# A change to a kernel

A Trainium2 kernel in raw Bass. Each change is traced through the code before it is run; then its result is given, and at the end why.

## The inputs

From the reference program:

~~~python
D_MODEL = 1024
BATCH = 1
SEQ = 256
DEPTH = 2
PLE_DIM = 256
N_NORMS = 6
EPS = 1e-6
D_RNN = 1024
N_RNN_BLOCKS = 16
RNN_BLOCK = D_RNN // N_RNN_BLOCKS
CONV_WIDTH = 4
LRU_C = 8.0
N_DIFF_HEADS = 8
DIFF_HEAD_DIM = 64
DIFF_V_DIM = 2 * DIFF_HEAD_DIM
D_QK = N_DIFF_HEADS * 2 * DIFF_HEAD_DIM
D_ATTN = N_DIFF_HEADS * DIFF_V_DIM
ROPE_THETA = 10000.0
Q_BLOCK = 128
D_FF = 3584
N_EXPERTS = 8
TOP_K = 2
N_DENSE_LAYERS = (DEPTH + 1) // 2
N_MOE_LAYERS = DEPTH // 2
D_IN = 2 * D_RNN + 2 * D_QK + D_ATTN + 2 * D_MODEL
SPLIT_POINTS = (D_RNN, 2 * D_RNN, 2 * D_RNN + D_QK, 2 * D_RNN + 2 * D_QK,
                2 * D_RNN + 2 * D_QK + D_ATTN, 2 * D_RNN + 2 * D_QK + D_ATTN + D_MODEL)
kernel_name = 'hybrid_rglru_diffattn_moe_block'
~~~

The reference program's inputs, by name, type and shape:

~~~text
x: float32 [1, 256, 1024]
p: float32 [2, 1, 256, 256]
positions: int32 [1, 256]
norm_g: float32 [2, 6, 1024]
w_in: float32 [2, 1024, 7168]
conv_w: float32 [2, 4, 1024]
conv_b: float32 [2, 1024]
lru_wa: float32 [2, 16, 64, 64]
lru_ba: float32 [2, 1024]
lru_wx: float32 [2, 16, 64, 64]
lru_bx: float32 [2, 1024]
lru_lam: float32 [2, 1024]
diff_lambda: float32 [2, 4, 64]
subln_g: float32 [2, 128]
w_proj_a: float32 [2, 1024, 1024]
w_proj_b: float32 [2, 1024, 1024]
w_out: float32 [2, 1024, 1024]
ffn_w_gate: float32 [1, 1024, 3584]
ffn_w_up: float32 [1, 1024, 3584]
ffn_w_down: float32 [1, 3584, 1024]
router_w: float32 [1, 1024, 8]
moe_w_gate: float32 [1, 8, 1024, 3584]
moe_w_up: float32 [1, 8, 1024, 3584]
moe_w_down: float32 [1, 8, 3584, 1024]
ple_w_proj: float32 [2, 256, 1024]
ple_w_gate: float32 [2, 1024, 1024]
~~~

## The kernel

This version passes the check below. Parts that the changes do not touch are left out, as marked.

~~~python
import math
from contextlib import ExitStack
import numpy as np
import concourse.bass as bass
from concourse import mybir
ALU = mybir.AluOpType
ACT = mybir.ActivationFunctionType
AX = mybir.AxisListType
F32 = mybir.dt.float32
F32R = mybir.dt.float32r
I32 = mybir.dt.int32
P = 128
D = 1024
SEQ = 256
DEPTH = 2
KT = D // P
BLK = SEQ // P
PLE = 256
PKT = PLE // P
N_NORMS = 6
EPS = 1e-6
HEADS = 8
HD = 64
D_FF = 3584
FT = D_FF // P
EXPERTS = 8
NEG = -1e30
TOKENS = P
MAX_EXTRA = 3
MAX_JOBS = EXPERTS + MAX_EXTRA
CH = 2048
RAW = 6
HC = CH // 2
SPL = 3
MIX = 40
GU = 28
FFN = 42
PP0 = MIX
FFN0 = PP0 + 1
GATE0 = FFN0 + FFN
BASE = (0, GATE0 + 4)
PLEP1 = BASE[1] + MIX
# ... lines 43 to 49 stand in the diff
LANE = 256
MOVING, HELD = 192, 0
assert FFN % RAW == 0 and FFN % SPL == 0
def bass_hybrid_rglru_diffattn_moe(nc, x, p, positions, norm_g, w_in, conv_w, conv_b, lru_wa, lru_ba, lru_wx,
                                   lru_bx, lru_lam, diff_lambda, subln_g, w_proj_a, w_proj_b, w_out, ffn_w_gate,
                                   ffn_w_up, ffn_w_down, router_w, moe_w_gate, moe_w_up, moe_w_down, ple_w_proj,
                                   ple_w_gate, inv_freq, out):
    ctx = ExitStack()
    with ctx:
        base0 = 16512
        cursor = [base0]
        def at(name, off, shape, dt=F32):
            return nc.alloc_sbuf_tensor_at(name, shape, dt, offset=off)
        def keep(name, shape, dt=F32):
            off = cursor[0]
            size = 4 * int(np.prod(shape[1:]))
            cursor[0] = off + (size + 31) // 32 * 32
            return at(name, off, shape, dt)
        raw = [keep(f"raw{i}", [P, CH]) for i in range(RAW)]
        first = cursor[0]
        whi = [keep(f"whi{i}", [P, CH], F32R) for i in range(SPL)]
        wlo = [keep(f"wlo{i}", [P, CH], F32R) for i in range(SPL)]
        X = keep("X", [P, BLK, D])
        PF = keep("PF", [P, DEPTH, PKT, SEQ])
        IDENT = keep("IDENT", [P, P])
        SGN = keep("SGN", [P, 1])
        ONES = keep("ONES", [P, P])
        BEFORE = keep("BEFORE", [P, P])
        IOTA = keep("IOTA", [P, P])
        MASK = keep("MASK", [P, SEQ])
        COS = keep("COS", [P, SEQ])
        SIN = keep("SIN", [P, SEQ])
        V1 = keep("V1", [P, 98])
        V2 = keep("V2", [P, P])
        SPLAM = keep("SPLAM", [P, DEPTH * KT])
        GSUB = keep("GSUB", [P, DEPTH])
        NLAM = keep("NLAM", [P, DEPTH])
        EPSC = keep("EPSC", [P, 1])
        RW = keep("RW", [P, KT, EXPERTS])
        SQJ = keep("SQJ", [P, 512])
# ... lines 90 to 103 left out
        KB = 1024
# ... lines 105 to 129 left out
        V = at("V", o_q + 16 * KB, [P, BLK, D])
# ... lines 131 to 146 left out
        PP = (at("PP0", o_sga, [P, BLK, D]), at("PP1", o_q + 16 * KB, [P, BLK, D]))
        PHI = at("PHI", o_rt + 12 * KB, [P, PKT, SEQ], F32R)
        PLO = at("PLO", o_rt + 14 * KB, [P, PKT, SEQ], F32R)
        GROW = (at("GROW0", o_q, [P, D]), at("GROW1", a1 + 56 * KB, [P, D]), at("GROW2", o_q + 8 * KB, [P, D]),
                at("GROW3", o_q, [P, D]), at("GROW4", a0 + 12 * KB, [P, D]), at("GROW5", o_q + 8 * KB, [P, D]))
        ZG = (at("ZG0", o_q + 4 * KB, [P, D]), at("ZG1", a1 + 60 * KB, [P, D]), at("ZG2", o_q + 12 * KB, [P, D]),
              at("ZG3", o_q + 4 * KB, [P, D]), at("ZG4", a0 + 52 * KB, [P, D]), at("ZG5", o_q + 12 * KB, [P, D]))
        ZGB = {2: at("ZGB2", o_q + 16 * KB, [P, D]), 5: at("ZGB5", o_sga, [P, D])}
        SQR = (at("SQR0", o_q + 20 * KB, [P, 256]), at("SQR1", o_sga + 4 * KB, [P, 256]))
        Z = (at("Z0", o_q, [P, BLK, D]), at("Z1", a0 + 16 * KB, [P, BLK, D]))
        HF = at("HF", o_rt, [P, KT, SEQ])
        HROW = at("HROW", o_rt + 8 * KB, [P, D])
        HTOK = at("HTOK", o_gel, [P, BLK, D])
        HTH = at("HTH", a0, [P, BLK, D], F32R)
        HTL = at("HTL", a0 + 8 * KB, [P, BLK, D], F32R)
        XGH = at("XGH", a1, [P, KT, TOKENS], F32R)
        XGL = at("XGL", a1 + 4 * KB, [P, KT, TOKENS], F32R)
# ... lines 164 to 166 left out
        FACC = at("FACC", o_q, [P, BLK, D])
        FTWO = at("FTWO", a0, [P, BLK, D])
        XROW = at("XROW", a0 + 8 * KB, [P, D])
# ... lines 170 to 173 left out
        S = at("S", o_m + 2 * KB, [P, SEQ])
        JT = at("JT", o_m + 3 * KB, [P, 2 + 2 * BLK, MAX_EXTRA, EXPERTS])
        MA = at("MA", o_q + 8 * KB, [P, 2, 512])
        Y = at("Y", o_m + 4 * KB, [P, D])
# ... lines 178 to 206 left out
        h_rows = nc.dram_tensor("h_rows", (SEQ, D), F32, kind="Internal").ap()
        y_rows = nc.dram_tensor("y_rows", (SLOTS + 1, D), F32, kind="Internal").ap()
        lists = nc.dram_tensor("lists", (SLOTS + TOKENS, 2), F32, kind="Internal").ap()
        B = [ctx.enter_context(nc.psum_tensor(f"bank{i}", [P, 512], F32)) for i in range(8)]
# ... lines 211 to 215 left out
        s_pe = sem("s_pe")
# ... lines 217 to 308 left out
        m_s = sem("m_s")
        m_d = sem("m_d")
        m_t0 = sem("m_t0")
        m_g = sem("m_g")
        m_gh = sem("m_gh")
        m_gl = sem("m_gl")
# ... lines 315 to 327 left out
        m_dc = sem("m_dc")
        m_dt = sem("m_dt")
        m_sr = sem("m_sr")
        m_p = sem("m_p")
        m_a = sem("m_a")
        m_t = sem("m_t")
        m_th = sem("m_th")
        m_tl = sem("m_tl")
        s_out = sem("s_out")
        def eva(layer, c):
            return 12 * layer + c - 3
        def evd(layer, c):
            return 24 * layer + (c + 1 if c < 4 else c - 11)
        def by_scalar(c):
            return 4 <= c < 16
        def rows(w):
            return w.rearrange("(k p) n -> p k n", p=P)
        def straight(bank):
            return bank[:, :].rearrange("p (n a) -> p a n", a=2)
        def by_halves(row):
            return row.rearrange("p (a n) -> p a n", a=2)
        def half(h):
            return slice(512 * h, 512 * h + 512)
        def order(n, b, h):
            return 2 * b + h + 1 if n in (1, 4) else 2 * h + b + 1
        def zcount(n, b, h):
            return 4 * n + order(n, b, h)
        def xcount(n, b, h):
            return 4 * n + 2 * b + h + 1
        def pcount(n, b, h):
            return {2: 0, 4: 5, 5: 9}[n] + order(n, b, h)
        def part(q):
            return slice(512 + 256 * q, 768 + 256 * q)
        def hcount(m, b, h):
            return 4 * (m if m < 4 else m - 1) + (2 * h + b + 1 if m in (0, 3) else 2 * b + h + 1)
        def tcount(m, b, h):
            return 4 * m + (2 * h + b + 1 if m == 0 else 2 * b + h + 1)
        block = ctx.enter_context(nc.Block())
        Z_BANK = ((4, 5), (6, 7))
        PP_BANK = ((0, 4), (1, 5))
# ... lines 368 to 374 stand in the diff
                if isinstance(jobs, int) and b + FFN * jobs < RAW:
                    pass
                else:
                    sp.wait_ge(s_lo, 2 * (b - RAW + 1) + 2 * FFN * jobs)
                sp.dma_start(raw[b % RAW][:, :].rearrange("p (k n) -> p k n", k=k), src).then_inc(s_w[b % RAW], 16)
            def mixer(layer):
                b = BASE[layer]
                wi = rows(w_in[layer])
                for c in range(28):
                    if layer == 0 and c == 1:
                        sp.wait_ge(s_ld1, 16 * N_LD1)
                    if layer == 0 and c == 2:
                        sp.dma_start(DL[:, :, :],
                                     diff_lambda.rearrange("l j d -> (l j) d").partition_broadcast(P)).then_inc(s_ld2, 16)
                        sp.dma_start(PT[:, :, :], p.rearrange("l b (k t) d -> t (l b k) d", t=P)).then_inc(s_ld2, 16)
                        sp.dma_start(RW[:, :, :], rows(router_w[0])).then_inc(s_ld2, 16)
                    col = GROUP[c // 4] * D + (c % 4) * 256
                    load(b + c, 0, wi[:, :, col:col + 256], 8)
                for n, w in enumerate((w_proj_a, w_proj_b)):
                    for c in range(4):
                        load(b + 28 + 4 * n + c, 0, rows(w[layer])[:, :, 256 * c:256 * c + 256], 8)
                quarters(b + 36, 0, w_out[layer])
            def quarters(b, jobs, w):
                for c in range(4):
                    kk = 4 * (c % 2)
                    load(b + c, jobs, rows(w)[:, kk:kk + 4, half(c // 2)], 4)
            def embed(b, layer):
                load(b, 0, rows(ple_w_proj[layer]), 2)
# ... lines 403 to 412 stand in the diff
                sp.dma_start(X[:, blk, :], x[0, P * blk:P * blk + P, :]).then_inc(s_ldx[blk], 16)
            sp.dma_start(POSI[:, :], positions.partition_broadcast(P)[:, 0, :]).then_inc(s_ld0, 16)
            sp.dma_start(IFR[:, :], inv_freq).then_inc(s_ld0, 16)
            mixer(0)
            embed(PP0, 0)
            gate, up = rows(ffn_w_gate[0]), rows(ffn_w_up[0])
            for s in range(2):
                load(FFN0 + 2 * s, 0, gate[:, :, 256 * s:256 * s + 256], 8)
                load(FFN0 + 2 * s + 1, 0, up[:, :, 256 * s:256 * s + 256], 8)
            with sp.Fori(0, 2) as it:
                for s in range(2, 8):
                    for n, w in enumerate((gate, up)):
                        b = FFN0 + 2 * s + n
                        sp.wait_ge(s_lo, 2 * (b - RAW + 1) + 24 * it)
                        sp.dma_start(raw[b % RAW][:, :].rearrange("p (k n) -> p k n", k=8),
                                     w[:, :, bass.ds(it * 1536 + 256 * s, 256)]).then_inc(s_w[b % RAW], 16)
            for d in range(14):
                load(FFN0 + GU + d, 0, rows(ffn_w_down[0])[:, 2 * d:2 * d + 2, :], 2)
            quarters(GATE0, 0, ple_w_gate[0])
            mixer(1)
            embed(PLEP1, 1)
            with sp.Fori(0, EXPERTS) as j:
                expert(j, j)
            sp.wait_ge(r_j, 1)
            jobs = sp.value_load(JINFO[0:1, 0:1], min_val=EXPERTS, max_val=MAX_JOBS)
            for extra in range(MAX_EXTRA):
                with sp.If(jobs > EXPERTS + extra):
                    e = sp.value_load(JINFO[0:1, 1 + extra:2 + extra], min_val=0, max_val=EXPERTS - 1)
                    expert(EXPERTS + extra, e)
            quarters(MOE0, jobs, ple_w_gate[1])
            for blk in range(BLK):
                for h in range(2):
                    sp.wait_ge(s_xn, xcount(5, blk, h))
                    sp.dma_start(out[0, P * blk:P * blk + P, half(h)], X[:, blk, half(h)]).then_inc(s_out, 16)
            sp.wait_ge(s_out, 64)
        @block.gpsimd
        def _(pool):
            pool.memset(IDENT[:, :], 0.0).then_inc(s_pool, 1)
            pool.memset(SGN[:, :], 1.0).then_inc(s_sgn, 1)
            pool.memset(ONES[:, :], 1.0).then_inc(s_pool, 1)
# ... lines 453 to 464 left out
            for n, (row, fill) in enumerate(((96, -1.0), (64, 1.0), (32, -1.0))):
# ... lines 466 to 472 left out
            def gates(layer):
                for kind, w in enumerate((lru_wa, lru_wx)):
# ... lines 475 to 497 left out
            pool.wait_ge(s_pe, 2 * (FFN0 + FFN))
            gain_row(GROW[2], 0, 5, s_g)
            pool.wait_ge(s_pe, 2 * (GATE0 + 2))
# ... lines 501 to 515 left out
            pool.dma_start(y_rows[TOKENS * (EXPERTS - 1):SLOTS, :].rearrange("(j s) d -> s j d", s=TOKENS),
                           Y[:, :].unsqueeze(1).to_broadcast([P, MAX_EXTRA + 1, D])).then_inc(m_yd, 16)
# ... lines 518 to 532 left out
            with pool.Fori(0, jobs - 1) as j:
                pool.wait_ge(m_nx, j + 1)
                pool.wait_ge(m_gl, 2 * j + 2)
# ... lines 536 to 542 left out
            pool.wait_ge(m_gl, 2 * jobs)
# ... lines 544 to 548 left out
            for b in range(BLK):
                for c, dst in enumerate((FACC, FTWO)):
# ... lines 551 to 561 left out
        def _(act):
# ... lines 563 to 567 left out
            for s, n in ((m_s, 2), (m_y, 2)):
                act.sem_inc(s, n)
            def load(dst, src, s):
                act.dma_start(dst, src).then_inc(s, 16)
            load(R1[0:96, :], norm_g.rearrange("l n (t p) -> (l n t) p", p=P), s_ld1)
            load(R1[96:98, :], subln_g, s_ld1)
            at_row = 0
            for v in (conv_w.rearrange("l j (t p) -> (l j t) p", p=P), conv_b.rearrange("l (t p) -> (l t) p", p=P),
# ... lines 576 to 578 left out
                load(R2[at_row:at_row + n, :], v, s_ld1)
                at_row += n
            def hi(b, jobs=0, parts=range(2)):
                act.wait_ge(s_w[b % RAW], 16 * (b // RAW + 1) + 16 * (FFN // RAW) * jobs)
                for e in parts:
                    if not (isinstance(jobs, int) and b + FFN * jobs < SPL):
                        act.wait_ge(s_pe, 2 * (b - SPL) + e + 1 + 2 * FFN * jobs)
                    r = slice(HC * e, HC * e + HC)
# ... lines 587 to 596 left out
            def square_z(n, b, h):
                if n in (0, 3):
                    if b == 0:
                        act.wait_ge(s_z, (1 if n == 0 else 8) + h)
                    else:
                        act.wait_ge(s_pe, 2 * (BASE[n // 3] + 36 + 2 * h + 2))
                    square(B[Z_BANK[b][h]][:, :], ssz(b, h), s_zq)
                elif n == 1:
                    if (b, h) == (1, 1):
                        act.wait_ge(s_pe, 2 * (FFN0 + FFN))
# ... lines 607 to 609 left out
                else:
                    act.wait_ge(s_zp, pcount(n, b, h))
                    src = FACC if n == 4 else Z[n // 3]
                    square(src[:, b, part(0) if n != 4 and (b, h) == (1, 1) else half(h)], ssz(b, h), s_zq)
            def root_z(n, b):
# ... lines 615 to 620 left out
                nc.scalar.activation(stat(DZ, b), LAST[:, 0:1] if halved else ssz(b, 1), ACT.Sqrt, bias=stat(BZ, b),
                                     scale=1.0 / D).then_inc(s_zs, 1)
# ... lines 623 to 629 left out
            def root_x(m, b):
                act.wait_ge(s_xb, 2 * m + b + 1)
                act.wait_ge(s_xq, 4 * m + 2 * b + 2)
                nc.scalar.activation(stat(DX, b), ssx(b, 1), ACT.Sqrt, bias=stat(BX, b),
                                     scale=1.0 / D).then_inc(s_xs, 1)
# ... lines 635 to 697 left out
            def mixer(layer):
                b = BASE[layer]
                for c in range(MIX - 4):
# ... lines 701 to 710 left out
                    elif 12 <= c < 16:
# ... lines 712 to 718 left out
                    elif c == 20:
                        act.wait_ge(s_evd, evd(layer, 19))
                        nc.scalar.activation(GEL[:, :, :], GEL[:, :, :], ACT.Gelu_apprx_tanh).then_inc(s_ge, 1)
                    elif c == 22:
# ... lines 723 to 783 left out
            def embed(layer, b, h):
                if (b, h) == (1, 1):
                    act.wait_ge(s_pe, 2 * ((PP0, PLEP1)[layer] + 1))
# ... lines 787 to 789 left out
            def gate_part(layer, jobs, q):
                if q == 0:
                    act.wait_ge(s_zh, layer + 1)
                else:
                    act.wait_ge(s_pe, 2 * ((MOE0 if layer else GATE0) + 4) + 2 * FFN * jobs)
                act.wait_ge(s_rc, 6 * layer + 6)
                nc.scalar.activation(Z[layer][:, 1, part(q)], B[PP_LAST[q]][:, 0:256], ACT.Sigmoid,
                                     scale=stat(RC, 1)).then_inc(s_pg, 1)
            def gate(layer, jobs, b, h):
# ... lines 799 to 801 left out
                else:
                    act.wait_ge(s_pe, 2 * ((MOE0 if layer else GATE0) + 2 * h + 2) + 2 * FFN * jobs)
# ... lines 804 to 831 left out
            def dense(s, b, it):
                for n in range(2):
                    nb = b + n + SPL
                    act.wait_ge(s_w[nb % RAW], 16 * (nb // RAW + 1) + 32 * it)
                    for e in range(2):
                        act.wait_ge(s_pe, 2 * (b + n) + e + 1 + 24 * it)
                        r = slice(HC * e, HC * e + HC)
# ... lines 839 to 851 left out
            for d in range(12):
                if d == 8:
                    table(ACT.Sqrt)
                hi(FFN0 + GU + d + SPL)
# ... lines 856 to 903 left out
            hi(MOE0)
            gained(4, 0, 0, HF, s_hf)
            square_z(3, 1, 1)
            root_z(3, 1)
            gained(4, 0, 1, HF, s_hf)
            square_x(4, 0)
            root_x(4, 0)
            gained(4, 1, 0, HF, s_hf)
            gained(4, 1, 1, HF, s_hf)
            square_x(4, 1)
            root_x(4, 1)
            for b in range(BLK):
                for h in range(2):
                    embed(1, b, h)
            table(ACT.Exp)
            hi(MOE0 + 1)
            for n in range(4):
                if n == 3:
                    act.wait_ge(r_d, 1)
                    nc.scalar.activation(SM[:, 52:54], SM[:, 50:52], ACT.Exp).then_inc(r_e, 1)
                act.wait_ge(r_ht, n + 1)
                nc.scalar.activation(HTH[:, n // 2, half(n % 2)], HTOK[:, n // 2, half(n % 2)],
                                     ACT.Copy).then_inc(r_th, 1)
            for u in range(2):
                act.wait_ge(m_t0, 2 * u + 1)
                nc.scalar.activation(XGH[:, 4 * u:4 * u + 4, :], B[G_BANK[u]][:, :].rearrange("p (t s) -> p t s", t=4),
                                     ACT.Copy).then_inc(m_gh, 1)
            hi(MOE0 + 2)
            act.wait_ge(m_hd, 32)
            act.wait_ge(r_j, 1)
            jobs = act.value_load(JINFO[0:1, 0:1], min_val=EXPERTS, max_val=MAX_JOBS)
            def job(j, last):
                nc.scalar.activation(JUNK[:, :], EPSC[:, :], ACT.Silu)
                for c in range(FFN):
                    if c == FFN - 1:
                        act.wait_ge(s_pe, 2 * (MOE0 + FFN) + 2 * FFN * j)
                        act.wait_ge(m_yd, 16 * j + 32)
                        act.wait_ge(m_nx, j + 1)
                        for h in range(2):
                            nc.scalar.activation(by_halves(Y[:, half(h)]), straight(B[4 + h]), ACT.Copy,
# ... lines 944 to 956 stand in the diff
                    if c in TURN_X:
                        u = TURN_X.index(c)
                        act.wait_ge(m_g, 2 * j + u + 1)
                        nc.scalar.activation(XGH[:, 4 * u:4 * u + 4, :],
                                             B[7][:, :].rearrange("p (t s) -> p t s", t=4), ACT.Copy).then_inc(m_gh, 1)
            with act.Fori(0, jobs - 1) as j:
                job(j, False)
            job(act.value_load(JINFO[0:1, 4:5], min_val=EXPERTS - 1, max_val=MAX_JOBS - 1), True)
            table(ACT.Sqrt)
            square_z(4, 0, 0)
            square_z(4, 0, 1)
            root_z(4, 0)
            hi(MOE0 + 2, jobs, (0,))
            high(5, 0, 0)
            high(5, 0, 1)
            square_z(4, 1, 0)
            square_z(4, 1, 1)
            root_z(4, 1)
            hi(MOE0 + 2, jobs, (1,))
            high(5, 1, 0)
            high(5, 1, 1)
            square_x(5, 0)
            root_x(5, 0)
            square_x(5, 1)
            root_x(5, 1)
            hi(MOE0 + 3, jobs)
            table(ACT.Sigmoid)
            gate(1, jobs, 0, 0)
            square_z(5, 0, 0)
            gate(1, jobs, 1, 0)
            square_z(5, 1, 0)
            gate(1, jobs, 0, 1)
            table(ACT.Sqrt)
            square_z(5, 0, 1)
            root_z(5, 0)
            table(ACT.Sigmoid)
            gate_part(1, jobs, 0)
            square_z(5, 1, 1)
            gate_part(1, jobs, 1)
            table(ACT.Sqrt)
            root_z(5, 1)
        @block.vector
        def _(dve):
# ... lines 1000 to 1014 left out
            def lo_half(b, e, jobs=0):
                dve.wait_ge(s_hi, 2 * b + e + 1 + 2 * FFN * jobs)
                r = slice(HC * e, HC * e + HC)
                v.tensor_tensor(wlo[b % SPL][:, r], raw[b % RAW][:, r], whi[b % SPL][:, r].bitcast(F32),
                                ALU.subtract).then_inc(s_lo, 1)
            for s, n in ((f_g, 2), (f_a, 2), (m_a, 2), (m_tl, 1)):
# ... lines 1021 to 1034 left out
            def bias_z(n, b):
                dve.wait_ge(s_zq, zcount(n, b, 0))
                v.tensor_scalar(stat(BZ, b), ssz(b, 0), 1.0 / D, EPS, ALU.mult, ALU.add).then_inc(s_zb, 1)
            def bias_last(n):
                dve.wait_ge(s_zq, zcount(n, 1, 0))
                link(v.tensor_scalar(stat(BZ, 1), ssz(1, 0), 1.0 / D, EPS, ALU.mult, ALU.add))
                dve.wait_ge(s_zq, zcount(n, 1, 1))
                v.scalar_tensor_tensor(out=stat(BZ, 1), in0=ssz(1, 1), scalar=1.0 / D, in1=stat(BZ, 1), op0=ALU.mult,
                                       op1=ALU.add).then_inc(s_zb, 1)
            def bias_x(m, b):
                dve.wait_ge(s_xq, 4 * m + 2 * b + 1)
                v.tensor_scalar(stat(BX, b), ssx(b, 0), 1.0 / D, EPS, ALU.mult, ALU.add).then_inc(s_xb, 1)
# ... lines 1047 to 1188 left out
            def mixer(layer):
                b = BASE[layer]
                for c in range(MIX - 4):
# ... lines 1192 to 1248 left out
                    if 32 <= c < 36:
                        i = c - 32
                        if c == 35:
                            dve.wait_ge(s_pe, 2 * (b + c + 1))
# ... lines 1253 to 1272 left out
            def embedded_part(layer, q):
                n = 3 * layer + 2
                dve.wait_ge(s_pg, 5 * layer + 4 + q)
                z = Z[layer][:, 1, part(q)]
                ins = v.tensor_tensor(z, z, PP[layer][:, 1, part(q)], ALU.mult)
# ... lines 1278 to 1284 left out
                last_g[1][1] = mark(v.tensor_tensor(ZGB[n][:, part(q)], z, GROW[n][:, part(q)], ALU.mult))
# ... lines 1286 to 1346 left out
            def dense(s, b, it):
                q = (b - FFN0) // 2 % 2
                fs, fa = (t[:, q, :].rearrange("p (t s) -> p t s", t=2) for t in (FS, FA))
                for n in range(2):
                    nb = b + n + SPL
                    for e in range(2):
                        dve.wait_ge(s_hi, 2 * nb + e + 1 + 24 * it)
                        r = slice(HC * e, HC * e + HC)
# ... lines 1355 to 1367 left out
                to = bass.ds(2 * s, 2) if not isinstance(s, int) else slice(2 * s, 2 * s + 2)
# ... lines 1369 to 1374 left out
            for d in range(12):
                lo(FFN0 + GU + d + SPL)
# ... lines 1377 to 1428 left out
            lo(MOE0)
# ... lines 1430 to 1466 left out
            def tokens_rest(n):
                dve.wait_ge(r_th, n + 1)
                r = (slice(None), n // 2, half(n % 2))
# ... lines 1470 to 1481 left out
            selection(slice(0, 1), m_d)
# ... lines 1483 to 1499 left out
            mine, slots, weights, index = JT[:, 0], JT[:, 1:1 + BLK], JT[:, 1 + BLK:1 + 2 * BLK], JT[:, 1 + 2 * BLK]
# ... lines 1501 to 1505 left out
            v.tensor_tensor(index, mine, each(IOTA[:, 0:EXPERTS]), ALU.mult)
# ... lines 1507 to 1511 left out
            v.tensor_reduce(SM[:, 141:141 + MAX_EXTRA], index, AX.X, ALU.add)
# ... lines 1513 to 1515 left out
            v.tensor_copy(JINFO[:, 0:4], SM[:, 140:144]).then_inc(r_j, 1)
            for u in range(2):
                dve.wait_ge(m_t0, 2 * u + 2)
                v.tensor_copy(XGL[:, 4 * u:4 * u + 4, :],
                              B[G_BANK[2 + u]][:, :].rearrange("p (t s) -> p t s", t=4)).then_inc(m_gl, 1)
            def places():
                both = [P, BLK, EXPERTS]
                over_row, row, first, second = (PLACE[:, n] for n in range(4))
                shift = PLACE[:, 4, 0, :]
                expert = IOTA[:, 0:EXPERTS]
                dve.wait_ge(m_no, 3)
                v.tensor_scalar(over_row, JR[:, :, 0:EXPERTS], float(TOKENS), None, ALU.is_ge)
                v.tensor_copy(TW[:, :, 0, 1:2], rt1(W1))
                v.tensor_copy(TW[:, :, 1, 1:2], rt1(W2))
                link(v.tensor_tensor(shift, count, expert, ALU.subtract))
                link(v.tensor_scalar(shift, shift, float(TOKENS), float((EXPERTS - 2) * TOKENS), ALU.mult, ALU.add))
                link(v.tensor_tensor(row, over_row, shift.unsqueeze(1).to_broadcast(both), ALU.mult))
                link(v.tensor_tensor(row, row, JR[:, :, 0:EXPERTS], ALU.add))
                link(v.scalar_tensor_tensor(out=row, in0=expert.unsqueeze(1).to_broadcast(both), scalar=float(TOKENS),
                                            in1=row, op0=ALU.mult, op1=ALU.add))
                v.tensor_tensor(first, row, rt(O1), ALU.mult)
                link(v.tensor_tensor(second, row, rt(O2), ALU.mult))
                v.tensor_reduce(ROWF[:, 0, :, 0:1], first, AX.X, ALU.add)
                v.tensor_scalar(SM[:, 136:137], SM[:, 140:141], float(TOKENS), -float(TOKENS), ALU.mult, ALU.add)
                link(v.tensor_reduce(ROWF[:, 0, :, 1:2], second, AX.X, ALU.add))
                full, kept = ROWF[:, 0, :, :], ROWF[:, 1, :, :]
                v.tensor_copy(RI[:, 0, :, :], full)
                late, rest_ = PLACE[:, 0, :, 0:2], PLACE[:, 0, :, 2:4]
                v.tensor_scalar(late, full, SM[:, 136:137], None, ALU.is_ge)
                link(v.tensor_scalar(rest_, full, -1.0, float(SLOTS), ALU.mult, ALU.add))
                link(v.tensor_tensor(late, late, rest_, ALU.mult))
                link(v.tensor_tensor(kept, full, late, ALU.add))
                v.tensor_copy(RI[:, 1, :, :], kept).then_inc(m_rows, 1)
            lo(MOE0 + 1)
            places()
            dve.wait_ge(r_j, 1)
            jobs = dve.value_load(JINFO[0:1, 0:1], min_val=EXPERTS, max_val=MAX_JOBS)
            with dve.Fori(0, jobs) as j:
                for c in range(FFN):
                    lo(MOE0 + c + SPL - 1, j)
                    if c == LATE:
# ... lines 1557 to 1574 stand in the diff
                    if c in TURN_X:
                        u = TURN_X.index(c)
                        dve.wait_ge(m_gh, 2 * j + 2 + u + 1)
                        v.tensor_tensor(XGL[:, 4 * u:4 * u + 4, :], B[7][:, :].rearrange("p (t s) -> p t s", t=4),
                                        XGH[:, 4 * u:4 * u + 4, :].bitcast(F32), ALU.subtract).then_inc(m_gl, 1)
            dve.wait_ge(m_dt, 1)
            v.tensor_copy(S[:, :], B[7][:, 0:SEQ]).then_inc(m_sr, 1)
            def combined(i):
                dve.wait_ge(m_p, i + 1)
                f = FACC[:, i // 2, half(i % 2)]
                v.tensor_tensor(f, f, B[i][:, :], ALU.add).then_inc(s_zp, 1)
            dve.wait_ge(m_fa, 4)
            combined(0)
            combined(1)
            gain_z(4, 0, 0)
            bias_z(4, 0)
            gain_z(4, 0, 1)
            add_z(4, 0)
            combined(2)
            combined(3)
            rest(5, 0, 0)
            gain_z(4, 1, 0)
            gain_z(4, 1, 1)
            bias_z(4, 1)
            inverse_z(4, 1)
            add_half(4, 1, 0)
            rest(5, 0, 1)
            add_half(4, 1, 1)
            lo_half(MOE0 + 2, 0, jobs)
            rest(5, 1, 0)
            lo_half(MOE0 + 2, 1, jobs)
            rest(5, 1, 1)
            bias_x(5, 0)
            inverse_x(5, 0)
            bias_x(5, 1)
            inverse_x(5, 1)
            lo(MOE0 + 3, jobs)
            embedded(1, 0, 0)
            gain_z(5, 0, 0)
            bias_z(5, 0)
# ... lines 1615 to 1624 left out
        def _(pe):
# ... lines 1626 to 1628 left out
            def three_turned(dst, w, x, sl_w, sl_x, start, stop):
                wh, wl = w[0][sl_w], w[1][sl_w]
                xh, xl = x[0][sl_x], x[1][sl_x]
                for n, (a, b) in enumerate(((xh, wh), (xh, wl), (xl, wh))):
                    ins = mm(dst, a, turns(b), start=start and n == 0, stop=stop and n == 2, skip_group_check=True)
                return ins
            def three(dst, w, x, sl_w, sl_x, weights_stay, start, stop):
# ... lines 1636 to 1638 left out
                for n, (a, b) in enumerate(terms):
                    ins = mm(dst, a, b, start=start and n == 0, stop=stop and n == 2, skip_group_check=True)
                return ins
            A = slice(None)
            def wslot(b):
                return whi[b % SPL], wlo[b % SPL]
            def split(b, e, jobs=0, turns=0):
                pe.wait_ge(s_lo, 2 * b + e + 1 + 2 * FFN * jobs + 24 * turns)
            def chunk8(b, x, bank, ready=None, jobs=0, turns=0):
                for k in range(KT):
                    if k % 4 == 0:
                        split(b, k // 4, jobs, turns)
                    if ready:
                        ready(k)
                    for t in range(2):
                        ins = three(B[bank][:, SEQ * t:SEQ * t + SEQ], wslot(b), x,
                                    (A, slice(256 * k + P * t, 256 * k + P * t + P)), (A, k, A), True,
                                    k == 0 and t == 0, k == KT - 1)
                    if k % 4 == 3:
                        ins.then_inc(s_pe, 1)
            def chunk8_first(b, m, bank, jobs=0):
                out = [B[bank][:, SEQ * t:SEQ * t + SEQ] for t in range(2)]
                for k in range(KT):
                    if k % 4 == 0:
                        split(b, k // 4, jobs)
                    if k % 4 == 0:
                        pe.wait_ge(s_hh, hcount(m, 1, k // 4))
                    for t in range(2):
                        cols = slice(256 * k + P * t, 256 * k + P * t + P)
# ... lines 1668 to 1670 left out
                for k in range(KT):
                    if k % 4 == 0:
                        pe.wait_ge(s_hl, hcount(m, 1, k // 4))
                    for t in range(2):
                        cols = slice(256 * k + P * t, 256 * k + P * t + P)
                        ins = mm(out[t], whi[b % SPL][:, cols], HL[:, k, :], start=False, stop=k == KT - 1,
                                 skip_group_check=True)
                    if k % 4 == 3:
                        ins.then_inc(s_pe, 1)
            def chunk8v(b, x, bank):
                for k in range(KT):
                    if k % 4 == 0:
                        split(b, k // 4)
                    for t in range(BLK):
                        ins = three(B[bank][:, 256 * t:256 * t + 256], wslot(b), x,
                                    (A, slice(256 * k, 256 * k + 256)), (A, k, slice(P * t, P * t + P)), False,
                                    k == 0 and t == 0, k == KT - 1)
                    if k % 4 == 3:
                        ins.then_inc(s_pe, 1)
            def tokens8(b, x, blk, k0, bank, release, ready=None, jobs=0, middle=None):
                for k in range(4):
                    if k % 2 == 0:
                        split(b, k // 2, jobs)
                    if ready:
                        ready(k0 + k)
                    ins = three(B[bank][:, :], wslot(b), x, (A, half(k)), (A, k0 + k, slice(P * blk, P * blk + P)),
                                False, k0 + k == 0, k0 + k == KT - 1)
                    if release and k % 2 == 1:
                        ins.then_inc(s_pe, 1)
# ... lines 1700 to 1702 left out
            def tokens8_first(b, m, blk, h, bank, release, jobs, middle=None):
                x = slice(P * blk, P * blk + P)
                pe.wait_ge(s_hh, hcount(m, blk, h))
                for k in range(4):
                    if k % 2 == 0:
                        split(b, k // 2, jobs)
# ... lines 1709 to 1715 left out
                for k in range(4):
                    ins = mm(B[bank][:, :], HL[:, 4 * h + k, x], whi[b % SPL][:, half(k)], start=False,
                             stop=h == 1 and k == 3, skip_group_check=True)
                    if release and k % 2 == 1:
                        ins.then_inc(s_pe, 1)
# ... lines 1721 to 1772 left out
            def scores(layer, h):
# ... lines 1774 to 1778 left out
                for m in range(2):
                    r = slice(HD * m, HD * m + HD)
                    mm(B[4 + m][:, 0:P], Q[r, h, 0:P], K[r, h, 0:P], start=True, stop=True)
                for m in range(2):
                    r = slice(HD * m, HD * m + HD)
                    ins = mm(B[4 + m][:, P:P + SEQ], Q[r, h, P:SEQ], K[r, h, :], start=True, stop=True)
                ins.then_inc(s_sc, 1)
            def turn(layer, h):
# ... lines 1787 to 1791 left out
                for i, c in enumerate((0, SEQ, SEQ + P)):
                    ins = nc.tensor.transpose(B[6][:, P * i:P * i + P], sc[:, c:c + P], IDENT[:, :])
                ins.then_inc(s_wt, 1)
            def values(layer, h):
# ... lines 1796 to 1801 left out
                c = slice(P * h, P * h + P)
# ... lines 1803 to 1818 left out
            def mixer(layer):
                b = BASE[layer]
                for c in range(MIX - 4):
# ... lines 1822 to 1829 left out
                    elif c < 28:
                        if c == 1:
                            chunk8(b + c, (HH, HL), bank, lambda k: inverse_row(3 * layer, 3) if k == 4 else None)
                        elif c:
# ... lines 1834 to 1836 left out
                    elif c < 32:
# ... lines 1838 to 1879 left out
            def embed(layer):
                b = (PP0, PLEP1)[layer]
                pe.wait_ge(s_pl, layer + 1)
                for blk in range(BLK):
                    for h in range(2):
                        last = (blk, h) == (1, 1)
                        for k in range(PKT):
                            split(b, k)
                            ins = three(B[PP_BANK[blk][h]][:, :], wslot(b), (PHI, PLO),
                                        (A, slice(D * k + 512 * h, D * k + 512 * h + 512)),
                                        (A, k, slice(P * blk, P * blk + P)), False, k == 0, k == PKT - 1)
                            if last:
                                ins.then_inc(s_pe, 1)
# ... lines 1893 to 1901 left out
            def embed_gates(b, jobs, layer):
# ... lines 1903 to 1910 left out
                for q in range(2):
                    if q:
                        pe.wait_ge(s_pg, 5 * layer + 1)
                    for k in range(KT):
                        if k % 2 == 0:
                            split(b + 2 + k // 4, k % 4 // 2, jobs)
                        ins = three(B[PP_LAST[q]][:, 0:256], wslot(b + 2 + k // 4), (HH, HL),
                                    (A, slice(512 * (k % 4) + 256 * q, 512 * (k % 4) + 256 * q + 256)),
                                    (A, k, slice(P, 2 * P)), False, k == 0, k == KT - 1)
                        if q and k % 2 == 1:
                            ins.then_inc(s_pe, 1)
# ... lines 1922 to 1926 left out
            def dense(s, b, it):
                q = (b - FFN0) // 2 % 2
                for n in range(2):
# ... lines 1930 to 1934 left out
                    elif isinstance(s, int) and s == 0:
# ... lines 1936 to 1944 left out
            def down(d, k, blk, h):
                b = FFN0 + GU + d
                split(b, k)
                return three(B[Z_BANK[blk][h]][:, :], wslot(b), (FH, FL),
                             (A, slice(D * k + 512 * h, D * k + 512 * h + 512)),
                             (A, 2 * d + k, slice(P * blk, P * blk + P)), False, d == 0 and k == 0, d == 13 and k == 1)
            pe.wait_ge(s_pp, 4)
            for d in range(12):
                pe.wait_ge(f_l, d + 1)
                for k in range(2):
# ... lines 1955 to 1957 left out
                    ins.then_inc(s_pe, 1)
            pe.wait_ge(f_l, 14)
            for blk in range(BLK):
                for h in range(2):
                    for d in (12, 13):
                        for k in range(2):
                            ins = down(d, k, blk, h)
                            if (blk, h) == (1, 1):
                                ins.then_inc(s_pe, 1)
# ... lines 1967 to 1977 left out
            turn_x(3, 1, 1)
            idle_work(4, 2)
            mixer(1)
            merge_out(1)
            embed(1)
            logits(1)
            def ranks():
                pe.wait_ge(r_sel, 1)
                sel = (SELR[:, 0, :], SELR[:, 1, :])
                mm(B[6][:, 0:8], BEFR[:, :], sel[0], start=True, stop=True)
                mm(B[6][:, 8:16], ONER[:, :], sel[0], start=True, stop=False)
                mm(B[6][:, 8:16], BEFR[:, :], sel[1], start=False, stop=True)
                mm(B[6][:, 16:24], ONER[:, :], sel[0], start=True, stop=False)
                mm(B[6][:, 16:24], ONER[:, :], sel[1], start=False, stop=True).then_inc(r_rk, 1)
            idle_work(7, 5)
            ranks()
            idle_work(7, 3)
            def gather(u, bank=7):
                src = HTH if u < 2 else HTL
                for i in range(4):
                    t = 4 * (u % 2) + i
                    for b in range(BLK):
                        ins = mm(B[bank][:, P * i:P * i + P], src[:, b, P * t:P * t + P], DSEL[:, b, :],
                                 start=b == 0, stop=b == BLK - 1)
                ins.then_inc(m_t0, 1)
            def scatter(i, bank):
                mm(B[bank][:, :], S[:, P * (i // 2):P * (i // 2) + P], Y[:, half(i % 2)], start=True,
                   stop=True).then_inc(m_p, 1)
            pe.wait_ge(m_d, 1)
            for u in (0, 2, 1, 3):
                if u < 2:
                    pe.wait_ge(r_th, 3 + u)
                else:
                    pe.wait_ge(r_tl, 1 + u)
                if u == 3:
                    pe.wait_ge(m_gh, 1)
                gather(u, G_BANK[u])
            pe.wait_ge(s_pp, 8)
            pe.wait_ge(r_j, 1)
            jobs = pe.value_load(JINFO[0:1, 0:1], min_val=EXPERTS, max_val=MAX_JOBS)
# ... lines 2018 to 2027 stand in the diff
                            pe.wait_ge(m_a if part else m_s, 7 * j + (f + 1 if f else 2))
                        for k in range(4):
                            kt = 4 * (part % 2) + k
                            if k % 2 == 0:
                                split(b, k // 2, j)
                            ins = three_turned(B[bank][:, :], wslot(b), (XGH, XGL), (A, slice(512 * k, 512 * k + 512)),
                                               (A, kt, A), kt == 0, kt == KT - 1)
                            if k % 2 == 1:
                                ins.then_inc(s_pe, 1)
                    else:
                        d = c - GU
                        if d == 0:
                            pe.wait_ge(m_y, 2 * j + 2)
                        if d % 2 == 0:
                            pe.wait_ge(m_tl, 7 * j + 2 + d // 2)
                        for k in range(2):
                            split(b, k, j)
                            for h in range(2):
                                ins = three_turned(B[4 + h][:, :], wslot(b), (ATH, ATL),
# ... lines 2047 to 2054 stand in the diff
                            ins = nc.tensor.transpose(B[6][:, P * i:P * i + P], MA[:, f % 2, P * i:P * i + P],
                                                      IDENT[:, :])
                        ins.then_inc(m_t, 1)
                    if c in TURN_X:
                        u = TURN_X.index(c)
                        if u == 0:
                            pe.wait_ge(m_x, 16 * j + 16)
                        pe.wait_ge(m_gl, 2 * j + 2 + u)
                        for i in range(4):
                            t = 4 * u + i
                            ins = nc.tensor.transpose(B[7][:, P * i:P * i + P], XROW[:, P * t:P * t + P], IDENT[:, :])
                        ins.then_inc(m_g, 1)
            pe.wait_ge(m_dc, jobs)
            pe.wait_ge(m_gl, 2 * jobs + 2)
            for t in range(BLK):
                ins = nc.tensor.transpose(B[7][:, P * t:P * t + P], DC[:, t, :], IDENT[:, :])
            ins.then_inc(m_dt, 1)
            pe.wait_ge(m_sr, 1)
            for i in range(4):
                if i < 2:
                    pe.wait_ge(m_y, 2 * jobs + 1 + i)
                scatter(i, i)
            idle_work(7, 3)
            turn_x(5, 0, 0)
            turn_x(5, 0, 1)
            idle_work(5, 1)
            embed_gates(MOE0, jobs, 1)
_INS = ['x', 'p', 'positions', 'norm_g', 'w_in', 'conv_w', 'conv_b', 'lru_wa', 'lru_ba', 'lru_wx', 'lru_bx', 'lru_lam',
        'diff_lambda', 'subln_g', 'w_proj_a', 'w_proj_b', 'w_out', 'ffn_w_gate', 'ffn_w_up', 'ffn_w_down', 'router_w',
        'moe_w_gate', 'moe_w_up', 'moe_w_down', 'ple_w_proj', 'ple_w_gate']
def kernel(**inputs):
    import numpy as _np
    import concourse.bacc as _bacc
    from concourse import mybir as _mybir
    from concourse.bass_utils import run_bass_kernel_spmd as _run
    nc = _bacc.Bacc("TRN2", target_bir_lowering=False, num_devices=1)
    given = {name: _np.ascontiguousarray(inputs[name]) for name in _INS}
    freq = 10000.0 ** (-_np.arange(0, HD, 2, dtype=_np.float64) / HD)
    given['inv_freq'] = _np.tile(freq.astype(_np.float32), 4).reshape(P, 1)
    arrays, args = {}, []
    for name, a in given.items():
        arrays[f"in_{name}_dram"] = a
        args.append(nc.dram_tensor(f"in_{name}_dram", a.shape, _mybir.dt.from_np(a.dtype), kind="ExternalInput").ap())
    args.append(nc.dram_tensor("out_0_dram", (1, SEQ, D), F32, kind="ExternalOutput").ap())
# ... lines 2099 to 2101 left out
~~~

## The check

Each version is built for the chip and then run in the instruction-level simulator with its race detector on. The run must end, and the outputs must be finite and agree with the reference within bounds. A version can fail by a data race, a semaphore race, a deadlock, NaN or inf, wrong values, a read of memory that it has not written, or a refusal by the build. The simulator fills memory that was never written with NaN and refuses most reads of bytes that still belong to an earlier tile.

## Change 1, to the kernel above

~~~diff
--- before.py
+++ after.py
@@ -43,7 +43,11 @@
 MOE0 = PLEP1 + 1
 GROUP = (1, 2, 3, 4, 0, 5, 6)
 N_LD0, N_LD1, N_LD2 = 2, 7, 3
-TURN_X = (31, 34)
+TURN_X = (32, 34)
+WIDE = 24
+GATED = (3, 4, 11, 12, 19, 20, 25)
+PAIRED = (7, 8, 15, 16, 23, 24, 27)
+TURN_M = (9, 12, 17, 20, 25, 28, 30)
 LISTED = 8
 LATE = 38
 SLOTS = MAX_JOBS * TOKENS
@@ -368,7 +372,7 @@
         PP_LAST = (5, 0)
         T_BANK = (((4, 6), (5, 7)), ((2, 3), (2, 3)), ((2, 3), (2, 3)), ((6, 7), (2, 3)), ((2, 3), (2, 3)),
                   ((6, 7), (2, 3)))
-        G_BANK = (7, 2, 3, 7)
+        G_BANK = (7, 1, 3, 7)
         @block.sync
         def _(sp):
             def load(b, jobs, src, k):
@@ -403,10 +407,13 @@
             def expert(jobs, e):
                 wg, wu, wd = (w[0, bass.ds(e, 1)].rearrange("a (k p) n -> p (a k) n", p=P)
                               for w in (moe_w_gate, moe_w_up, moe_w_down))
-                for f in range(7):
+                for g in range(3):
                     for n, w in enumerate((wg, wu)):
-                        for h in range(2):
-                            load(MOE0 + 4 * f + 2 * n + h, jobs, w[:, 4 * h:4 * h + 4, 512 * f:512 * f + 512], 4)
+                        for h in range(4):
+                            load(MOE0 + 8 * g + 4 * n + h, jobs, w[:, 2 * h:2 * h + 2, 1024 * g:1024 * g + 1024], 2)
+                for n, w in enumerate((wg, wu)):
+                    for h in range(2):
+                        load(MOE0 + 24 + 2 * n + h, jobs, w[:, 4 * h:4 * h + 4, 3072:3584], 4)
                 for d in range(14):
                     load(MOE0 + GU + d, jobs, wd[:, 2 * d:2 * d + 2, :], 2)
             for blk in range(BLK):
@@ -944,13 +951,13 @@
                                                  scale=WNOW[:, 0:1]).then_inc(m_y, 1)
                     if not last or c < FFN - 1:
                         hi(MOE0 + c + SPL, j)
-                    if c < GU and c % 4 == 1:
-                        f = c // 4
+                    if c in GATED:
+                        f = GATED.index(c)
                         act.wait_ge(m_a, 7 * j + (f + 1 if f else 2))
                         nc.scalar.activation(by_halves(MS[:, f % 2, :]), straight(B[2 * (f % 2)]),
                                              ACT.Silu).then_inc(m_s, 1)
-                    if c % 4 == 2 and 6 <= c <= 30:
-                        f = (c - 6) // 4
+                    if c - 1 in TURN_M:
+                        f = TURN_M.index(c - 1)
                         act.wait_ge(m_t, 7 * j + f + 1)
                         nc.scalar.activation(ATH[:, 4 * f:4 * f + 4, :], B[6][:, :].rearrange("p (t s) -> p t s", t=4),
                                              ACT.Copy).then_inc(m_th, 1)
@@ -1557,18 +1564,19 @@
                         for b in range(BLK):
                             ins = v.tensor_scalar(DC[:, b, :], IOTA[:, :], JR[:, b, bass.ds(j, 1)], None, ALU.is_equal)
                         ins.then_inc(m_dc, 1)
-                    if c < GU and c % 4 == 3:
-                        f = c // 4
+                    if c in PAIRED:
+                        f = PAIRED.index(c)
+                        up = 8 * (f // 2) + 7 if f < 6 else c
                         dve.wait_ge(m_s, 7 * j + f + 3)
-                        dve.wait_ge(s_pe, 2 * (MOE0 + c + 1) + 2 * FFN * j)
+                        dve.wait_ge(s_pe, 2 * (MOE0 + up + 1) + 2 * FFN * j)
                         v.tensor_tensor(by_halves(MA[:, f % 2, :]), by_halves(MS[:, f % 2, :]),
                                         straight(B[2 * (f % 2) + 1]), ALU.mult).then_inc(m_a, 1)
                     if c == LISTED:
                         dve.wait_ge(m_ll, 16)
                         v.tensor_copy(WNOW[:, :], LIST[:, bass.ds(j, 1), 1])
                         v.tensor_copy(NEXT[:, :], LIST[:, bass.ds(j + 1, 1), 0]).then_inc(m_nx, 1)
-                    if c % 4 == 2 and 6 <= c <= 30:
-                        f = (c - 6) // 4
+                    if c - 1 in TURN_M:
+                        f = TURN_M.index(c - 1)
                         dve.wait_ge(m_th, 7 * j + f + 1)
                         v.tensor_tensor(ATL[:, 4 * f:4 * f + 4, :], B[6][:, :].rearrange("p (t s) -> p t s", t=4),
                                         ATH[:, 4 * f:4 * f + 4, :].bitcast(F32), ALU.subtract).then_inc(m_tl, 1)
@@ -2018,10 +2026,22 @@
             with pe.Fori(0, jobs) as j:
                 for c in range(FFN):
                     b = MOE0 + c
-                    if c < 2:
-                        pe.wait_ge(m_gh, 2 * j + 1 + c)
-                        pe.wait_ge(m_gl, 2 * j + 1 + c)
-                    if c < GU:
+                    if c in (0, 2):
+                        pe.wait_ge(m_gh, 2 * j + 1 + c // 2)
+                        pe.wait_ge(m_gl, 2 * j + 1 + c // 2)
+                    if c < WIDE:
+                        g, part = c // 8, c % 8
+                        if part % 4 == 0:
+                            pe.wait_ge(m_a if part else m_s, 7 * j + 2 * g + 2)
+                        for k in range(2):
+                            kt = 2 * (part % 4) + k
+                            split(b, k, j)
+                            for h in range(2):
+                                ins = three_turned(B[2 * h + part // 4][:, :], wslot(b), (XGH, XGL),
+                                                   (A, slice(D * k + 512 * h, D * k + 512 * h + 512)),
+                                                   (A, kt, A), kt == 0, kt == KT - 1)
+                            ins.then_inc(s_pe, 1)
+                    elif c < GU:
                         f, part = c // 4, c % 4
                         bank = 2 * (f % 2) + part // 2
                         if part % 2 == 0:
@@ -2047,8 +2067,8 @@
                                                    (A, slice(D * k + 512 * h, D * k + 512 * h + 512)),
                                                    (A, 2 * d + k, A), d == 0 and k == 0, d == 13 and k == 1)
                             ins.then_inc(s_pe, 1)
-                    if c % 4 == 1 and 5 <= c < 30:
-                        f = (c - 5) // 4
+                    if c in TURN_M:
+                        f = TURN_M.index(c)
                         pe.wait_ge(m_a, 7 * j + f + 3)
                         pe.wait_ge(m_tl, 7 * j + f + 1)
                         for i in range(4):
~~~

### Trace

1. Hunks in order.
 - Constants: `TURN_X` 31→32; new `WIDE`, `GATED`, `PAIRED`, `TURN_M`.
 - `G_BANK[1]` 2→1: the second HTH gather lands in B1.
 - `expert`: chunks 0–23 become [2 k-tiles × 1024 columns]; 24–27 keep [4 × 512]; `raw`, `s_w`.
 - ACT `job`: Silu at `GATED` trips (MS, B0/B2, `m_s`), ATH copy one trip after `TURN_M`.
 - DVE loop: product at `PAIRED` trips (MA, B1/B3, `m_a`), ATL one trip after `TURN_M`.
 - PE loop: XG waits at c=0 and 2, wide branch over B0–B3, MA transposes into B6 at `TURN_M`.

2. Chunk contents. For g=1, n=0, h=2 the load is chunk 8+2=10 with k-tiles 4,5 and columns 1024–2047. PE at c=10 has g=1, part=2, `kt = 2 * (part % 4) + k` = 4,5, and reads `D * k + 512 * h`. This matches a raw row viewed as `(k n)` with k=2, n=1024. The last wide load ends at column 3072, and the tail starts there. Half e of a chunk is 1024 columns, which is exactly k=e, so `split(b, k, j)` waits for the right half. The up half gives parts 4–7. Column block f = 2g+h lands in `B[2 * h + part // 4]`, meaning gate in B[2(f%2)] and up in B[2(f%2)+1], where ACT and DVE look. For f=6, chunks 24–27 use B0/B1, the same rule.

3. PSUM groups. Each output is a whole bank `B[...][:, :]`, 512 fp32. Two groups are open together, but in different banks (B0 with B2, or B1 with B3). The Trainium skill's PSUM page limits the clearing by a first matmul to its own 2 KiB bank, so neither group clears the other. Start is at kt=0 (part%4==0, k=0) and stop at kt=7, once per bank. `s_pe` still rises twice per chunk, after the h loop, and PE matmuls complete in order on the TensorE page, so h=0 is covered by the increment on h=1.

4. Is a gate read before it is complete? ACT at c=3 first runs `hi(MOE0 + c + SPL, j)`, whose wait is `2 * (b - SPL) + e + 1`: both halves of chunk 3. That finishes gates 0 and 1, read at c=3 and 4. Likewise 11/12, 19/20, and 25 for f=6. The trips agree.

5. Is an up bank read before it is complete? For f=0..5, `up = 8 * (f // 2) + 7` gives 7,7,15,15,23,23; for f=6 it is 27. DVE waits for that chunk explicitly, and on `m_s` ≥ 7j+f+3, which with the initial 2 means f+1 gates done.

6. Are banks overwritten too early?
 - g=1: c=8 waits `m_s` ≥ 7j+4, so gates 0 and 1 have left B0/B2. c=12 waits `m_a` ≥ 7j+4, so products 0 and 1 have left B1/B3. g=2 needs 7j+6 on each.
 - f=6: c=24 needs `m_s` ≥ 7j+7, gates 0–4, and the last B0 gate is f=4. c=26 needs `m_a` ≥ 7j+7, product 4, the last reader of B1.
 - Next job, c=0: `m_s` ≥ 7(j+1)+2, all seven gates; c=4: all seven products.

7. MS and MA slots. For f ≥ 2, Silu f waits `m_a` ≥ 7j+f+1, products up to f-2, the same slot; f=0 and f=1 wait `m_a` ≥ 7j+2, all products of the old job. MA f=2 is written at DVE c=15 after chunk 15, while its slot was transposed at PE c=9. f=3: transposed at 12, written after chunk 15. f=4: 17 before 23. f=5: 20 before 23. f=6: 25 before 27. In a new job f=0 is written after chunk 7, and f=6 of the old job was transposed at 30. In-order PE completion orders all of these.

8. Transposes and ATH/ATL. PE at c=9 waits `m_a` ≥ 7j+3 (DVE c=7) and `m_tl` ≥ 7j+1. ACT copies at c=10, DVE subtracts at c=10. At c=12: `m_a` ≥ 7j+4 (DVE c=8), `m_tl` ≥ 7j+2 (DVE c=10). Pairs further on: 17 needs DVE 15 and 13; 20 needs 16 and 18; 25 needs 23 and 21; 28 needs 24 and 26; 30 needs 27 and 29. B6 is therefore free each time. Down chunk 28 needs `m_tl` ≥ 7j+2 (f=0), chunk 40 needs 7j+8 (f=6, DVE c=31). ATH of the next job is written after its own `m_t`, behind the old down matmuls.

9. Deadlock? Entering trip c, DVE has split c+2 before any other wait, and ACT has split c+3 once chunk c is done.
 - DVE at c=10 waits for ACT c=10, which needs chunk 10 and transpose 9. Chunk 10 needs DVE c=8, which needs chunk 7 and ACT c=4: no ring.
 - DVE at c=26 waits for ACT c=26, which needs chunk 26; that needs `lo` at DVE c=24, and `m_a` from c=23.
 - DVE at c=31 waits for ACT c=31, needing chunk 31 and transpose 30; transpose 30 needs `m_tl` of f=5 from DVE c=29 and `m_a` of f=6 from c=27.
 - ACT c=25 needs `m_a` from DVE c=23, which needs gates from ACT c=19 and chunk 23.
 Every edge points to an earlier trip or an earlier action of the same trip.

10. `TURN_X` at 32: PE waits `m_x`, `m_gl` ≥ 2j+2, then writes B7. ACT and DVE act at c=32 behind chunk 32. PE at 34 needs `m_gl` ≥ 2j+3 from DVE c=32, which has already split chunk 34. XGH was last read at c=27, ahead of the transposes. At the next job, c=0 and 1 read tiles 0–3 (u=0, counts 2j+1) and c=2 starts at tile 4 with 2j+2. `c // 2` delivers those counts.

11. `G_BANK[1]` = 1. Gather order is 0,2,1,3 on banks 7,3,1,7; readers use `G_BANK[u]` (ACT: 7,1) and `G_BANK[2 + u]` (DVE: 3,7). c=0 writes B0 and B2, neither being drained; B1/B3 are written at c=4, after c=2 demanded both counts at 2. Bank 7 reuse keeps `m_gh` ≥ 1.

12. Does the gather hit B1 while the embedding of block 1 still sits there? `PP_BANK` puts (1,0) in B1, and `pe.wait_ge(s_pp, 8)` comes after the gathers. But gather u=1 waits `r_th` ≥ 4, raised by an ACT copy issued after all four `embed(1, b, h)` calls. The skill calls the ScalarE queue strict FIFO. The same reliance covers WNOW, released through `m_nx` on the copy behind it. The body of ACT's `embed` is partly left out, but its calls for all four (b,h) stand before the HTH loop.

13. After the loop, scatter into B0–B3 follows `m_dc` ≥ jobs, raised by DVE at c=38, behind every product; Silu reads precede those products.

14. Weighed: no fault found. The riskiest new access is the gather into B1, closed by `pe.wait_ge(r_th, 3 + u)` behind the embedding copies in ACT order. The schedule tables agree with the counts, and the forecast is that the version should pass.

Verdict before the run: it passes the check (chance of passing: 88 in 100).

### Result

The version passed the check. It also gave the right result on a Trainium2 chip.

## Why change 1 passed

A near version failed with a data race:

~~~text
PsumBankConflict: PSUM bank conflict (core 0): PE WRITE(bank2) and the earlier Activation READ(bank2) both use PSUM bank 2, partitions 0-31, and nothing orders them: the earlier instruction is Activation instruction #709 and engine PE is only synchronized with Activation instructions through #708.
Prior Instruction I-3137 : ACT Activation wait:S[m_t0]>=3 out=[dt.float32r@XGH_144_set+512:[[1024, 128], [1, 512]]] in=[dt.float32@bank2_set:[[512, 128], [1, 512]], 0, 1, 0] func=ActivationFunctionType.Copy  update:S[m_gh]++1
[cut]
~~~

From that version to this one:

~~~diff
--- before.py
+++ after.py
@@ -373,5 +373,5 @@
         T_BANK = (((4, 6), (5, 7)), ((2, 3), (2, 3)), ((2, 3), (2, 3)), ((6, 7), (2, 3)), ((2, 3), (2, 3)),
                   ((6, 7), (2, 3)))
-        G_BANK = (7, 2, 3, 7)
+        G_BANK = (7, 1, 3, 7)
         @block.sync
         def _(sp):
~~~

The easiest place to break it was the first job's entry. The wide branch opens two gate banks at once: at `c` = 0, `B[2 * h + part // 4]` is B0 and then B2, behind waits that ask only `m_gh` ≥ 1 and `m_gl` ≥ 1. The second counts are awaited at `c` = 2.

In the near version `G_BANK[1]` is 2, so gather u=1 fills B2. The message's reader fits it: `S[m_t0]>=3` is `2 * u + 1` with u=1, `XGH_144_set+512` is tile 4, and its update is the second `m_gh`. The PE writer is likely the h=1 matmul of `c` = 0, which only the first `m_gh` count orders.

`G_BANK = (7, 1, 3, 7)` moves that gather to B1, first rewritten at `c` = 4, after `pe.wait_ge(m_gh, 2 * j + 1 + c // 2)` at `c` = 2 asked for 2.

In the earlier kernel bank 2 was safe: chunks 0 to 3 used B0 and B1, and `c` = 1 already awaited count 2.

The rule is the message's, and the Trainium skill's PSUM page agrees: a TensorE write and a ScalarE read of one bank × quadrant need an order. The near version on a chip: not run.

The trace in hindsight. The forecast was right. Step 11 decided it: B0 and B2 are "neither being drained" at `c` = 0, and B1/B3 come at `c` = 4 after counts of 2. That is the property the near version lacks. Recounted: `m_s` and `m_a` start at 2, so `c` = 24 asks for gates 0–4 and `c` = 26 for products 0–4; the transposes' `m_tl` counts match DVE trips 10 to 31. Step 12 rests partly on ACT's `embed`, whose body is largely left out; the clean run settles its B1 doubt for the checker. The run also ended, which settles step 9's deadlock question. No second fault was named.

To carry over. When a loop is changed to fill two PSUM banks at once, list which banks its first trip now writes and check that each one's last reader before the loop is covered by the waits of that trip, since waits placed for the old bank order may come too late.
